# A change to a kernel

A Trainium2 kernel in raw Bass. Each change is traced through the code before it is run; then its result is given, and at the end why.

## The inputs

From the reference program:

~~~python
D_MODEL = 1024
BATCH = 1
SEQ = 1024
DEPTH = 1
DEC_BATCH = 8
DEC_SEQ = 8
PAST_LEN = 1024
PAGE_SIZE = 128
HEAD_DIM = 64
RWKV_HEADS = 4
RWKV_W = RWKV_HEADS * HEAD_DIM
W_LORA = 32
A_LORA = 32
G_LORA = 64
RWKV_PROJ = 3 * RWKV_W + W_LORA + A_LORA + G_LORA
GN_EPS = 64e-5
GMLP_GROUPS = 4
GMLP_W = GMLP_GROUPS * HEAD_DIM
CHUNK = 128
LN_EPS = 1e-5
SB_HEADS = 8
SB_W = SB_HEADS * HEAD_DIM
Q_BLOCK = 128
SB_BIAS_INIT = -6.0
D_MIX = RWKV_W + GMLP_W + SB_W
P_TOTAL = RWKV_PROJ + 2 * GMLP_W + 3 * SB_W
N_GROUPS = 4
EXPERTS_PER_GROUP = 4
N_EXPERTS = N_GROUPS * EXPERTS_PER_GROUP
TOP_K = 2
D_EXPERT = 256
N_MOD = 6
RMS_EPS = 1e-6
kernel_name = "hymba_rwkv7_gmlp_stickbreak_hmoe_step"
~~~

The reference program's inputs, by name, type and shape:

~~~text
x_prompt: float32 [1, 1024, 1024]
x_sample: float32 [8, 8, 1024]
cache_k: float32 [1, 80, 128, 8, 64]
cache_v: float32 [1, 80, 128, 8, 64]
page_table: int32 [8, 8]
state_rwkv: float32 [1, 8, 4, 64, 64]
state_rwkv_shift: float32 [1, 8, 896]
c_prompt: float32 [1, 1024]
c_sample: float32 [8, 1024]
norm1_g: float32 [1, 1024]
norm2_g: float32 [1, 1024]
w_mod: float32 [1, 1024, 6144]
b_mod: float32 [1, 6144]
w_in: float32 [1, 1024, 2944]
rwkv_mu: float32 [1, 896]
rwkv_w0: float32 [1, 256]
rwkv_w_up: float32 [1, 32, 256]
rwkv_a0: float32 [1, 256]
rwkv_a_up: float32 [1, 32, 256]
rwkv_g_up: float32 [1, 64, 256]
rwkv_k_k: float32 [1, 256]
rwkv_k_a: float32 [1, 256]
rwkv_r_k: float32 [1, 4, 64]
rwkv_ln_g: float32 [1, 256]
rwkv_ln_b: float32 [1, 256]
gmlp_ln_g: float32 [1, 256]
gmlp_ln_b: float32 [1, 256]
gmlp_ws: float32 [1, 4, 128, 128]
gmlp_bs: float32 [1, 4, 128]
sb_bias: float32 [1, 8]
w_out: float32 [1, 1024, 1024]
router_g_w: float32 [1, 1024, 4]
router_g_b: float32 [1, 4]
router_e_w: float32 [1, 1024, 16]
router_e_b: float32 [1, 16]
exp_wg: float32 [1, 16, 1024, 256]
exp_wu: float32 [1, 16, 1024, 256]
exp_wd: float32 [1, 16, 256, 1024]
final_g: float32 [1024]
~~~

## The kernel

This version passes the check below. Parts that the changes do not touch are left out, as marked.

~~~python
from contextlib import ExitStack
import numpy as np
import concourse.bass as bass
from concourse import mybir
F32 = mybir.dt.float32
I32 = mybir.dt.int32
U32 = mybir.dt.uint32
ALU = mybir.AluOpType
ACT = mybir.ActivationFunctionType
AXX = mybir.AxisListType.X
P = 128
D = 1024
KT = D // P
SEQ, SB, ST = 1024, 8, 8
NS = SB * ST
TOK = SEQ + NS
NT = SEQ // P
COLS = ((0, 512), (512, 1024), (1024, TOK))
HD = 64
# ... lines 20 to 23 left out
SBW, SH = 512, 8
OG = RPROJ
OQ = OG + 2 * GW
# ... lines 27 to 34 left out
def each(eng, n, body, unroll=2):
    full = n // unroll
    if full > 1:
        with eng.Fori(0, full) as i:
            for u in range(unroll):
                body(i * unroll + u, u, i)
    else:
        for t in range(full * unroll):
            body(t, t % unroll, t // unroll)
    for t in range(full * unroll, n):
        body(t, t % unroll, t // unroll)
# ... lines 46 to 60 left out
def wait_apart(eng, sem, value, passed):
    eng.wait_ge(sem, value)
    eng.sem_inc(passed, 1)
# ... lines 64 to 74 left out
    def sb(self, name, shape, dt=F32):
        return self.ctx.enter_context(self.nc.sbuf_tensor(f"{self.name}_{name}", shape, dt))
    def ps(self, name, shape, dt=F32):
        return self.ctx.enter_context(self.nc.psum_tensor(f"{self.name}_{name}", shape, dt))
# ... lines 79 to 84 left out
    ident, head_ones, neg_from, neg_ones = (keep[k] for k in ("ident", "head_ones", "neg_from", "neg_ones"))
# ... lines 86 to 89 left out
        for at, half in enumerate((0, HD)):
# ... lines 91 to 99 left out
        nc.gpsimd.affine_select(out=ident[:, :], in_=ident[:, :], compare_op=ALU.not_equal, fill=1.0,
                                base=0, pattern=[[-1, P]], channel_multiplier=1).then_inc(built, 1)
        nc.gpsimd.affine_select(out=neg_from[:, :], in_=neg_from[:, :], compare_op=ALU.is_ge, fill=0.0,
                                base=0, pattern=[[-1, P]], channel_multiplier=1).then_inc(built, 1)
# ... lines 104 to 116 left out
    hT, v_sb, v_g, R, c_T, ident = (keep[x_] for x_ in ("hT", "v_sb", "v_g", "R", "c_T", "ident"))
    MR, RING, QUADS = SB + 1, 4, P // MOD_M
    w_view = T["w_mod"].rearrange("(k p) n -> p k n", p=P)
# ... lines 120 to 126 left out
        w, bias = ph.sb("w", [P, RING, QUADS * MOD_COLS]), ph.sb("bias", [1, QUADS * MOD_COLS])
        x_own, junk = ph.sb("x_own", [P, 2, D]), ph.sb("junk", [P, 2, D])
        rows = ph.sb("sums", [P, MOD_COLS])
        gain_T, shift_T = ph.sb("gain_T", [P, KT, MR]), ph.sb("shift_T", [P, KT, MR])
        ss, ms, rt, rstd = (ph.sb(x_, [P, NT + 1]) for x_ in ("ss", "ms", "rt", "rstd"))
        ps_c, ps_mod = ph.ps("ps_c", [P, KT + 1, MR]), ph.ps("ps_mod", [P, MOD_COLS])
# ... lines 133 to 138 left out
        w_loaded = [ph.sem(f"w_loaded{u}") for u in range(RING)]
# ... lines 140 to 220 left out
                def turn(n):
                    m = rows_of(n)
                    pe.wait_ge(s["scaled"], n + 1)
                    if n >= 2:
                        pe.wait_ge(s["h_kept"], n - 1)
                    for k in range(KT):
                        last = nc.tensor.transpose(ps_h(n)[:, k, 0:m], x_of(n)[:, k * P:(k + 1) * P], ident[0:m, 0:m])
                    last.then_inc(s["turned"], 1)
# ... lines 229 to 312 left out
CLIP = 20.0
STEPS = 21
def rwkv_project(nc, T, keep):
    hT, R = keep["hT"], keep["R"]
    w_view = T["w_in"].rearrange("(k p) n -> p k n", p=P)
# ... lines 318 to 322 left out
        carried, carried_T = ph.sb("carried", [SB, RPROJ]), ph.sb("carried_T", [P, RF, SB])
        lasts, last_rows = ph.sb("lasts", [P, RF, SB + 1]), ph.sb("last_rows", [SB + 1, RF, P])
        ps = ph.ps("ps", [P, 2, 1536])
        ps_c, ps_l = ph.ps("ps_c", [P, RF, SB]), ps[0:SB + 1, 1, :]
# ... lines 327 to 330 left out
        w_loaded = [ph.sem(f"w_loaded{u}") for u in range(2)]
# ... lines 332 to 337 left out
                def load(n, u, r):
                    sp.wait_ge(projected, n + 1)
                    sp.dma_start(w[:, u, :, :], w_view[:, :, bass.ds(n * P, P)]).then_inc(w_loaded[u], 16)
# ... lines 341 to 351 left out
                    last = nc.tensor.transpose(ps_c[:, f, :], carried[:, f * P:(f + 1) * P], keep["ident"][0:SB, 0:SB])
                last.then_inc(carried_turned, 1)
                def project(n, u, r):
                    pe.wait_ge(w_loaded[u], r * 16 + 16)
                    pe.wait_ge(p_kept, n + 1)
                    for lo, hi in COLS:
                        for k in range(KT):
                            last = nc.tensor.matmul(ps[:, u, lo:hi], w[:, u, k, :], hT[:, k, lo:hi],
                                                    start=(k == 0), stop=(k == KT - 1))
                    last.then_inc(projected, 1)
# ... lines 362 to 364 left out
                    last = nc.tensor.transpose(ps_l[:, f * P:(f + 1) * P], lasts[:, f, :], keep["ident"][:, :])
# ... lines 366 to 407 left out
    masks, blocks, own, I2, ident = (keep[x_] for x_ in ("masks", "blocks", "own", "I2", "ident"))
# ... lines 409 to 414 left out
        step(nc.gpsimd.affine_select(out=ap, in_=ap, compare_op=op, fill=0.0, base=base, pattern=pattern,
                                     channel_multiplier=mult))
    for h in range(2):
        rows = slice(h * HD, h * HD + HD)
# ... lines 419 to 424 left out
        for ap, pattern in ((masks["s"][rows, :, :], [[0, 3], [-ST, SB], [0, ST]]), (own[rows, :], [[-ST, SB]])):
# ... lines 426 to 428 left out
        for x_ in "ps":
# ... lines 430 to 437 left out
    w_view = T["w_mod"].rearrange("(k p) n -> p k n", p=P)
# ... lines 439 to 444 left out
        cols = {x_: ph.sb(x_, [P, 2]) for x_ in ("w0", "a0", "k_k", "k_a", "r_k", "k_0")}
# ... lines 446 to 452 left out
        (loaded, masked, lora_in, w_up, a_up, g_up, w_sig, a_sig, g_kept, squared, sums, did) = (ph.sem(x_) for x_ in (
            "loaded", "masked", "lora_in", "w_up", "a_up", "g_up", "w_sig", "a_sig", "g_kept", "squared", "sums", "did"))
# ... lines 455 to 470 left out
                def load(i):
                    k, wide = i % KT, i // KT + 1
                    if i >= RING:
                        sp.wait_ge(mod_step, i - RING + 1)
                    sp.dma_start(w_mod[:, i % RING, :], w_view[:, k, wide * MOD_WIDE:(wide + 1) * MOD_WIDE]).then_inc(mod_loaded[i % RING], 16)
                def store(wide):
                    sp.wait_ge(mod_kept, wide + 1)
                    for j in range(QUADS):
                        at = (wide + 1) * MOD_WIDE + j * MOD_COLS
                        sp.dma_start(mod_rows[:, at:at + MOD_COLS], mod_sum[j * MOD_M:j * MOD_M + MR, wide, :]).then_inc(mod_stored, 16)
# ... lines 481 to 615 left out
def rwkv_chunks(nc, T, keep):
    gates, bonus = keep["rwkv_g"], keep["bonus"]
    R, B, mT, ends = keep["R"], keep["B"], keep["mT"], keep["ends"]
    head_ones = keep["head_ones"]
    TURNS = NT
    HALF = [slice(0, HD), slice(HD, P)]
# ... lines 622 to 624 left out
    with Phase(nc, "rc") as ph:
        RING = 3
# ... lines 627 to 634 left out
        S = ph.sb("S", [P, 2, 2, C])
# ... lines 636 to 654 left out
        with nc.Block() as block:
# ... lines 656 to 672 left out
            def _(pe):
# ... lines 674 to 730 left out
                def square(n, k):
                    L, N = pw[:, (k - 1) % RING, L_, :, :], pw[:, (k - 1) % RING, N_, :, :]
# ... lines 733 to 1033 left out
def gated_mlp(nc, T, keep):
    hT, mT, v_g, ident = keep["hT"], keep["mT"], keep["v_g"], keep["ident"]
    G = GG * NT
    parts = [(slice(0, P), slice(0, NT), G, 0), (slice(0, NS), slice(NT, NT + 1), GG, 1)]
    with Phase(nc, "gm") as ph:
# ... lines 1039 to 1052 left out
        def groups(t, part, size=None):
            rows, tiles, n, _ = part
            return t[rows, tiles, :].rearrange("p t (g c) -> p (t g) c", c=HD)
        with nc.Block() as block:
            @block.sync
            def _(sp):
# ... lines 1059 to 1061 left out
                for x_ in range(GG):
                    rows = slice(x_ % 2 * HD, x_ % 2 * HD + HD)
                    sp.dma_start(bs[rows, x_ // 2, :], T["gmlp_bs"][x_:x_ + 1, :].to_broadcast([HD, P])).then_inc(loaded, 16)
                    sp.dma_start(bs_s[rows, x_ // 2, :], T["gmlp_bs"][x_:x_ + 1, 0:ST].to_broadcast([HD, ST])).then_inc(loaded, 16)
# ... lines 1066 to 1073 left out
            def _(pool):
                nc.gpsimd.memset(ws_s[:, :, :], 0.0).then_inc(zeroed, 1)
                pool.wait_ge(loaded, 16 * (3 + 2 * GG + SB))
                nc.gpsimd.affine_select(out=ws[:, :, :], in_=ws[:, :, :], compare_op=ALU.is_ge, fill=0.0, base=0,
                                        pattern=[[0, GG], [-1, P]], channel_multiplier=1).then_inc(masked, 1)
                nc.gpsimd.affine_select(out=ws_s[:, :, :], in_=ws_s[:, :, :], compare_op=ALU.is_ge, fill=0.0, base=0,
                                        pattern=[[0, GG], [-1, NS]], channel_multiplier=1).then_inc(masked, 1)
            @block.tensor
            def _(pe):
# ... lines 1083 to 1099 left out
                for x_ in range(GG):
                    rows, cols = at(x_)
                    nc.tensor.matmul(ps_s[rows, x_ // 2 * NS:(x_ // 2 + 1) * NS], v_g[0:NS, NT, cols], ws_sT[:, x_, :],
                                     start=True, stop=True)
                for x_ in range(GG):
                    rows, cols = at(x_)
# ... lines 1106 to 1111 left out
            def _(act):
                for rows, tiles, _, _ in parts:
                    nc.scalar.activation(v_g[rows, tiles, :], v_g[rows, tiles, :], ACT.Gelu_apprx_tanh).then_inc(gelus, 1)
# ... lines 1115 to 1117 left out
                for f, ps in enumerate((ps_u, ps_u1)):
                    act.wait_ge(u_done, f + 1)
                    nc.scalar.activation(mT[:, 2 + f, :], ps[:, 0:TOK], ACT.Gelu_apprx_tanh).then_inc(u_kept, 1)
                act.wait_ge(turned, 1)
                nc.scalar.activation(wsT[:, :, :].rearrange("p g t -> p (g t)"), ps_s[:, :], ACT.Copy).then_inc(turned_kept, 1)
                nc.scalar.activation(ws_sT[:, :, :].rearrange("p g t -> p (g t)"), ps_u[0:NS, 0:GG * NS],
                                     ACT.Copy).then_inc(turned_kept, 1)
            @block.vector
            def _(dve):
# ... lines 1127 to 1131 left out
                for i, part in enumerate(parts):
                    rows, tiles, n, _ = part
# ... lines 1134 to 1138 left out
                    step(nc.vector.tensor_scalar(mean, mean, 1.0 / HD, None, ALU.mult))
                    step(nc.vector.tensor_tensor(v, v, bc(mean, 2, HD), ALU.subtract))
                    step(nc.vector.tensor_tensor(s, v, v, ALU.mult))
                    step(nc.vector.tensor_reduce(ms, s, axis=AXX, op=ALU.add))
                    step(nc.vector.tensor_scalar(ms, ms, 1.0 / HD, LN_EPS, ALU.mult, ALU.add))
                    dve.wait_ge(rooted, i + 1)
                    step(nc.vector.reciprocal(rt, rt))
                    step(nc.vector.tensor_tensor(v, v, bc(rt, 2, HD), ALU.mult))
                    t = v_g[rows, tiles, :]
                    dve.wait_ge(loaded, 16 * (3 + 2 * GG + SB))
                    step(nc.vector.tensor_tensor(t, t, bc(g[rows, :], 1, m_tiles), ALU.mult))
                    step(nc.vector.tensor_tensor(t, t, bc(b[rows, :], 1, m_tiles), ALU.add))
                assert count[0] == LN_STEPS
                dve.wait_ge(u_kept, 2)
                for f in range(2):
                    dve.wait_ge(mixes, f + 1)
                    step(nc.vector.tensor_tensor(mixed[:, f, 0:SEQ].rearrange("p (n t) -> p n t", n=NT),
                                                 ps_m[:, f, :].rearrange("p (n t) -> p n t", n=NT), bc(bs[:, f, :], 1, NT), ALU.add))
                    step(nc.vector.tensor_tensor(mixed[:, f, SEQ:].rearrange("p (n t) -> p n t", n=SB),
                                                 ps_s[:, f * NS:(f + 1) * NS].rearrange("p (n t) -> p n t", n=SB),
                                                 bc(bs_s[:, f, :], 1, SB), ALU.add))
# ... lines 1160 to 1193 stand in the diff
        def cols(b):
            return slice(of(b)[2], WT)
        def z_of(b):
            return ps_z[:, b // 2 % SLOTS, b % 2, cols(b)]
        def diagonal(b):
# ... lines 1199 to 1397 stand in the diff
    FT, HC = SBW // P, SH * ST
    TWO = 2 * ST
    GROUP = P // FT
    HALF = NPAGE // 2
    group = lambda f, n=GROUP: slice(f * GROUP, f * GROUP + n)
    used_rows = ident[:, :].rearrange("p (f c) -> p f c", f=FT)[:, :, 0:TWO]
    with Phase(nc, "sa") as ph:
        k, v = ph.sb("k", [P, 2, NPAGE, SBW]), ph.sb("v", [P, 2, NPAGE, SBW])
        table = ph.sb("table", [1, SB * NPAGE], I32)
        kt = ph.sb("kt", [P, 2, FT, HALF * P])
        q_all, q_seq = ph.sb("q_all", [P, SB, FT, GROUP]), ph.sb("q_seq", [P, 2, FT, GROUP])
        z_rows = ph.sb("z_rows", [P, 2, HALF * P])
        q2 = ph.sb("q2", [P, FT, SB, TWO])
        bias = ph.sb("bias", [P, SH])
        head_bias = ph.sb("head_bias", [P, SH, ST])
        bias2 = ph.sb("bias2", [P, SB, HC])
        mask, mask_n = ph.sb("mask", [NS, SB, ST]), ph.sb("mask_n", [NS, FT, SB, TWO])
# ... lines 1415 to 1418 left out
        zb, zc, sp_, suf, a_in, A = (ph.sb(x_, [P, 2, NPAGE, HC]) for x_ in ("zb", "zc", "sp", "suf", "a_in", "A"))
        ps_t, ps_z = ph.ps("ps_t", [P, 2, 512]), ph.ps("ps_z", [P, 2, NPAGE, HC])
        ps_y, ps_o = ph.ps("ps_y", [P, 512]), ph.ps("ps_o", [P, FT, TWO])
        ps_n, ps_c = ph.ps("ps_n", [P, FT, SB, TWO]), ph.ps("ps_c", [P, FT, SB, TWO])
        ps_r = [ps[:].rearrange("p f b c -> p (f b c)") for ps in (ps_n, ps_c)]
        names = ("bias_loaded did masked new_z new_clipped new_logs new_cum new_a q_ready turned kt_kept "
                 "rows_done z_rows_kept q_staged z_done z_read clipped logged sp_done suf_done cum_done a_in_done a_done values_done rows_kept y_new_done y_new_kept y_turned y_kept table_loaded passed stage_passed")
# ... lines 1426 to 1429 left out
        with nc.Block() as block:
            @block.sync
            def _(sp):
                sp.dma_start(table[:, :], T["page_table"]).then_inc(g["table_loaded"], 16)
                sp.dma_start(bias[:, :], T["sb_bias"].to_broadcast([P, SH])).then_inc(g["bias_loaded"], 16)
                sp.wait_ge(g["table_loaded"], 16)
                def load(b, u, r):
                    wait_apart(sp, g["turned"], b * NPAGE + NPAGE, g["passed"])
                    pages = [sp.value_load(table[0:1, bass.ds(b * NPAGE + n, 1)], min_val=0, max_val=79) for n in range(NPAGE)]
                    for n, page in enumerate(pages):
                        sp.dma_start(k[:, u, n, :], T["cache_k"][bass.ds(page, 1), :, :].squeeze(0)).then_inc(k_loaded[u], 16)
                    wait_apart(sp, g["values_done"], b + 1, g["passed"])
                    for n, page in enumerate(pages):
                        sp.dma_start(v[:, u, n, :], T["cache_v"][bass.ds(page, 1), :, :].squeeze(0)).then_inc(v_loaded[u], 16)
                each(sp, SB, load)
            @block.gpsimd
            def _(pool):
                nc.gpsimd.memset(mask[:, :, :], 1.0).then_inc(g["masked"], 1)
                pool.wait_ge(g["masked"], 1)
                nc.gpsimd.affine_select(out=mask[:, :, :], in_=mask[:, :, :], compare_op=ALU.is_gt, fill=0.0, base=0,
                                        pattern=[[ST, SB], [1, ST]], channel_multiplier=-1).then_inc(g["masked"], 1)
                pool.wait_ge(g["masked"], 2)
                nc.gpsimd.affine_select(out=mask[:, :, :], in_=mask[:, :, :], compare_op=ALU.is_ge, fill=0.0, base=0,
                                        pattern=[[-ST, SB], [0, ST]], channel_multiplier=1).then_inc(g["masked"], 1)
                def stage(b, u, r):
                    wait_apart(pool, g["rows_done"], 2 * b + 2, g["stage_passed"])
                    nc.gpsimd.tensor_copy(q_seq[:, u, :, :], q_all[:, bass.ds(b, 1), :, :].squeeze(1)).then_inc(g["q_staged"], 1)
# ... lines 1457 to 1460 left out
            def _(pe):
                pe.sem_inc(g["turned"], 2 * NPAGE)
                pe.sem_inc(g["rows_done"], 4)
                pe.sem_inc(g["cum_done"], 2)
                pe.sem_inc(g["values_done"], 2)
                pe.wait_ge(g["q_ready"], 3)
                for f in range(FT):
                    last = nc.tensor.matmul(ps_n[0:NS, f, :, :], ks[:, f, :], q2[:, f, :, :], start=(f == 0), stop=False,
                                            skip_group_check=True)
                last.then_inc(g["new_z"], 1)
                pe.wait_ge(g["new_logs"], 2)
                nc.tensor.matmul(flat(ps_n[0:NS]), neg_from[0:NS, 0:NS], flat(zn), start=False, stop=True,
                                 skip_group_check=True)
                nc.tensor.matmul(flat(ps_c), neg_ones[0:NS, :], flat(zn), start=True, stop=True).then_inc(g["new_cum"], 1)
# ... lines 1475 to 1480 left out
                def turn(b, u, r, half):
                    if half == 0:
                        pe.wait_ge(k_loaded[u], r * (16 * NPAGE) + 16 * NPAGE)
                    for n in range(half * HALF, (half + 1) * HALF):
                        pe.wait_ge(g["kt_kept"], b * NPAGE + n + 1)
                        for f in range(FT):
                            last = nc.tensor.transpose(ps_t[:, n % 2, f * P:(f + 1) * P], k[:, u, n, f * P:(f + 1) * P], ident[:, :])
                        last.then_inc(g["turned"], 1)
                def score(b, u, half):
                    pe.wait_ge(g["q_staged"], b + 1)
                    pe.wait_ge(g["kt_kept"], b * NPAGE + (half + 1) * HALF + 2)
# ... lines 1492 to 1504 left out
                def sums(b, u, r):
                    pe.wait_ge(g["sp_done"], b + 1)
                    nc.tensor.matmul(row(ps_z[:, u]), neg_from[:, :], row(sp_[:, u]), start=False, stop=False, skip_group_check=True)
                    pe.wait_ge(g["suf_done"], b * (NPAGE - 1) + NPAGE - 1 + 2)
                    nc.tensor.matmul(row(ps_z[:, u]), neg_ones[:, :], row(suf[:, u]), start=False, stop=True,
                                     skip_group_check=True).then_inc(g["cum_done"], 1)
# ... lines 1511 to 1552 left out
                act.sem_inc(g["a_done"], 2)
# ... lines 1554 to 1560 left out
                def keep_keys(b):
                    for n in range(NPAGE):
                        act.wait_ge(g["turned"], b * NPAGE + n + 1 + 2 * NPAGE)
                        half, at = n // HALF, n % HALF * P
                        if n % HALF == 0:
                            act.wait_ge(g["rows_done"], 2 * b + half + 3)
                        nc.scalar.activation(kt[:, half, :, at:at + P], ps_t[:, n % 2, :].rearrange("p (f s) -> p f s", f=FT),
                                             ACT.Copy).then_inc(g["kt_kept"], 1)
                def logs(b, u):
                    act.wait_ge(g["clipped"], b + 1)
                    z = row(zc[:, u])
                    nc.scalar.activation(z, z, ACT.Exp).then_inc(g["logged"], 1)
                    act.wait_ge(g["logged"], 2 * b + 1)
                    nc.scalar.activation(z, z, ACT.Ln, bias=1.0).then_inc(g["logged"], 1)
                def weights(b, u):
                    act.wait_ge(g["values_done"], b + 1)
                    act.wait_ge(g["a_in_done"], b + 3)
                    nc.scalar.activation(row(A[:, u]), row(a_in[:, u]), ACT.Exp).then_inc(g["a_done"], 1)
# ... lines 1579 to 1645 left out
                    nc.vector.tensor_tensor(row(sp_[:, u]), row(zb[:, u]), row(zc[:, u]), ALU.max).then_inc(g["sp_done"], 1)
# ... lines 1647 to 1687 left out
def out_project(nc, T, keep, mod_rows, h2_rows):
    mT, x1, logits, ident = keep["mT"], keep["x1"], keep["logits"], keep["ident"]
    NL = NGR + NE
# ... lines 1691 to 1701 left out
        ps_o, ps_h, ps_l = ph.ps("ps_o", [P, 2, D]), ph.ps("ps_h", [P, KT, P]), ph.ps("ps_l", [P, NL])
# ... lines 1703 to 1706 left out
        w_loaded = [ph.sem(f"w_loaded{x_}") for x_ in range(2)]
# ... lines 1708 to 1720 left out
                def store(n, u, r):
                    m = rows_of(n)
                    sp.wait_ge(s["h2_done"], n + 1)
                    sp.dma_start(h2_rows[bass.ds(n * P, m), :], h2[0:m, u, :]).then_inc(stored[u], 16)
# ... lines 1725 to 1752 left out
                def turn(n, u):
                    m = rows_of(n)
                    pe.wait_ge(s["h2_done"], n + 1)
                    pe.wait_ge(s["ht_kept"], n + 1)
                    for k in range(KT):
                        last = nc.tensor.transpose(ps_h[:, k, 0:m], h2[0:m, u, k * P:(k + 1) * P], ident[0:m, 0:m])
                    last.then_inc(s["turned"], 1)
# ... lines 1760 to 1843 left out
def route(nc, T, keep, slot_token):
    logits, slots, gates, neg_ones = keep["logits"], keep["slots"], keep["gates"], keep["neg_ones"]
    N, EG = NT + 1, NE // NGR
# ... lines 1847 to 1849 left out
        before = ph.sb("before", [P, P])
# ... lines 1851 to 1860 left out
        run = ph.sb("run", [P, N * 2 + 1, NE])
        tiles, first = ph.sb("tiles", [P, NE]), ph.sb("first", [P, NE])
# ... lines 1863 to 1980 left out
def experts(nc, T, keep, h2_rows, slot_token, slot_rows):
    ident, unit_expert = keep["ident"], keep["expert"]
    FK, ROUNDS = DE // P, EU // 2
    HALVES = [slice(0, UNIT), slice(UNIT, P)]
# ... lines 1985 to 1995 left out
        here = ph.sb("here", [UNIT, 2], U32)
# ... lines 1997 to 2024 left out
                    def load(e):
                        for x_, name in enumerate(("exp_wg", "exp_wu")):
                            sp.dma_start(w1[:, u, x_, :, :],
                                         T[name][bass.ds(e, 1), :, :].squeeze(0).rearrange("(p k) f -> p k f", k=KT)).then_inc(w1_loaded[u], 16)
# ... lines 2029 to 2031 left out
                    def load(e):
                        sp.dma_start(wd[:, u, :, :], T["exp_wd"][bass.ds(e, 1), :, :].squeeze(0).rearrange("(p k) d -> p k d", k=FK)
                                     ).then_inc(wd_loaded[u], 16)
# ... lines 2035 to 2064 left out
                    nc.gpsimd.tensor_copy(here[:, u:u + 1], token[:, bass.ds(unit_of(u, r, last), 1)]).then_inc(s["here"], 1)
# ... lines 2066 to 2083 left out
                def turn(i, u, r):
                    pe.wait_ge(gathered[u], r * 16 + 16)
                    wait_apart(pe, s["x_kept"], i + 1, s["turn_passed"])
                    for k in range(KT):
                        final = nc.tensor.transpose(ps_x[:, k, :], x[:, u, :].rearrange("t (p k) -> t k p", k=KT)[:, k, :], ident[0:UNIT, 0:UNIT])
                    final.then_inc(s["turned"], 1)
# ... lines 2090 to 2202 left out
        final, squares = ph.sb("final", [P, D]), ph.sb("squares", [P, D])
# ... lines 2204 to 2288 left out
    keep = {}
# ... lines 2290 to 2295 left out
        keep["mT"] = whole.sb("mT", [P, KT, TOK])
# ... lines 2297 to 2302 left out
                keep["v_new"] = kv.sb("v_new", [NS, SBW])
                keep["qs"] = kv.sb("qs", [P, SH // 2, NS])
                keep["ks"] = kv.sb("ks", [P, SH // 2, NS])
                with Phase(nc, "mix") as mix:
                    keep["hT"] = mix.sb("hT", [P, KT, TOK])
                    keep["v_sb"] = mix.sb("v_sb", [P, NT + 1, SBW])
# ... lines 2309 to 2351 left out
    arrays, T = {}, {}
# ... lines 2353 to 2356 left out
        T[name] = nc.dram_tensor(f"in_{name}", a.shape, mybir.dt.from_np(a.dtype), kind="ExternalInput").ap()
    for name, shape, _ in OUTPUTS:
        T[name] = nc.dram_tensor(f"out_{name}", shape, F32, kind="ExternalOutput").ap()
# ... lines 2360 to 2370 left out
~~~

## The check

Each version is built for the chip and then run in the instruction-level simulator with its race detector on. The run must end, and the outputs must be finite and agree with the reference within bounds. A version can fail by a data race, a semaphore race, a deadlock, NaN or inf, wrong values, a read of memory that it has not written, or a refusal by the build. The simulator fills memory that was never written with NaN and refuses most reads of bytes that still belong to an earlier tile.

## Change 1, to the kernel above

~~~diff
--- before.py
+++ after.py
@@ -1160,34 +1160,35 @@
                     step(nc.vector.tensor_tensor(mT[:, 2 + f, :], mT[:, 2 + f, :], mixed[:, f, :], ALU.mult))
 def attention(nc, T, keep):
     hT, mT, v_sb, v_new, qs, ks = (keep[x_] for x_ in ("hT", "mT", "v_sb", "v_new", "qs", "ks"))
-    ident, neg_from, neg_ones = keep["ident"], keep["neg_from"], keep["neg_ones"]
+    ident, neg_from = keep["ident"], keep["neg_from"]
     w_view = T["w_in"].rearrange("(k p) n -> p k n", p=P)
     WT, TT = 512, 512 // P
+    THIRDS = ((0, 363), (363, 726), (726, TOK))
     steps = []
     for run in range(SEQ // WT):
         tiles = list(range(TT * run + TT - 1, -1, -1))
         lows = [max(0, s - TT * run) * P for s in tiles]
         for s, lo, before in zip(tiles, lows, [WT, *lows]):
             steps.append((run, s, lo, before, s == tiles[0], s == tiles[-1]))
-    NST, NR = len(steps), SEQ // WT
+    NST, NR, PAIRS = len(steps), SEQ // WT, SH // 2
     NB = 2 * NST
     SLOTS, BUF = 3, 4
+    QK_PARTS, TOK_PARTS = 8, 3
     HALVES = [slice(0, HD), slice(HD, P)]
+    LAST = slice(P - 32, P)
     with Phase(nc, "at") as ph:
         w = ph.sb("w", [P, 2, KT, P])
         qk = ph.sb("qk", [P, 2, SEQ])
         k_tok = ph.sb("k_tok", [P, NT + 1, P])
-        v_pair = ph.sb("v_pair", [P, NT, P])
-        k_s = ph.sb("k_s", [P, NS])
         bias = ph.sb("bias", [P, SH])
+        to_last = ph.sb("to_last", [P, 32])
         zc, sp_ = ph.sb("zc", [P, BUF, WT]), ph.sb("sp", [P, BUF, WT])
-        acc, A = ph.sb("acc", [P, 2, 2, WT]), ph.sb("A", [P, BUF, WT])
-        ps_z, ps_o = ph.ps("ps_z", [P, SLOTS, 2, WT]), ph.ps("ps_o", [P, NR, WT])
-        ps_q, ps_k = (ps_z[:, :, :, :].rearrange("p s h c -> p (s h c)")[:, x_ * 1536:(x_ + 1) * 1536] for x_ in range(2))
-        ps_t = ps_o[:, :, :].rearrange("p r c -> p (r c)")
-        ps_ts = ps_z[0:NS, SLOTS - 1, 1, 0:P]
-        names = ("bias_loaded w_loaded proj_done qk_kept ks_kept k_turned k_tok_kept k_stored z_done z_clipped exp_done "
-                 "ln_done sp_done sp_masked acc_done cum_done a_done a_masked av_done run_kept v_staged passed")
+        A = ph.sb("A", [P, BUF, WT])
+        ps_z, ps_o, ps_c = ph.ps("ps_z", [P, SLOTS, 2, WT]), ph.ps("ps_o", [P, WT]), ph.ps("ps_c", [P, WT])
+        third = lambda x_, c: ps_z[:, (3 * x_ + c) // 2, (3 * x_ + c) % 2, 0:THIRDS[c][1] - THIRDS[c][0]]
+        ps_ts = ps_z[0:NS, SLOTS - 1, 1, WT - P:WT]
+        names = ("bias_loaded w_loaded proj_done qk_kept k_turned k_tok_kept k_stored total_built z_done z_clipped exp_done "
+                 "ln_done sp_done sp_masked carried total_done cum_done a_done a_masked av_done run_kept")
         g = {x_: ph.sem(x_) for x_ in names.split()}
         def of(b):
             return steps[b // 2]
@@ -1199,199 +1200,226 @@
             return of(b)[1] >= TT * of(b)[0]
         n_diag = sum(diagonal(b) for b in range(NB))
         diag_before = [sum(diagonal(x_) for x_ in range(b)) for b in range(NB + 1)]
+        carried_before = [sum(not steps[x_][4] for x_ in range(i)) for i in range(NST + 1)]
+        totals_before = [sum(not steps[x_][5] for x_ in range(i)) for i in range(NST + 1)]
+        n_carried, n_totals = carried_before[NST], totals_before[NST]
         with nc.Block() as block:
             @block.sync
             def _(sp):
+                def store(j):
+                    sp.wait_ge(g["k_tok_kept"], TOK_PARTS * (j + 1))
+                    sp.dma_start(T["k_prompt"].rearrange("(n p) c -> p n c", p=P)[:, :, j * P:(j + 1) * P],
+                                 k_tok[:, 0:NT, :]).then_inc(g["k_stored"], 16)
+                    sp.dma_start(T["k_sample"][:, j * P:(j + 1) * P], k_tok[0:NS, NT, :]).then_inc(g["k_stored"], 16)
                 sp.dma_start(bias[:, :], T["sb_bias"].to_broadcast([P, SH])).then_inc(g["bias_loaded"], 16)
-                def load(j, u, r):
-                    wait_apart(sp, g["proj_done"], 2 * j + 2, g["passed"])
+                for j in range(PAIRS):
+                    if j:
+                        sp.wait_ge(g["proj_done"], 6 * j)
                     for x_ in range(2):
-                        sp.dma_start(w[:, x_, :, :], w_view[:, :, bass.ds(j * P + (OQ + x_ * SBW), P)]).then_inc(g["w_loaded"], 16)
-                    wait_apart(sp, g["k_tok_kept"], j + 2, g["passed"])
-                    sp.dma_start(T["k_prompt"].rearrange("(n p) c -> p n c", p=P)[:, :, bass.ds(j * P, P)],
-                                 k_tok[:, 0:NT, :]).then_inc(g["k_stored"], 16)
-                    sp.dma_start(T["k_sample"][:, bass.ds(j * P, P)], k_tok[0:NS, NT, :]).then_inc(g["k_stored"], 16)
-                each(sp, SH // 2, load, 1)
-                sp.wait_ge(g["k_stored"], 32 + SH // 2 * 32)
+                        at = OQ + x_ * SBW + j * P
+                        sp.dma_start(w[:, x_, :, :], w_view[:, :, at:at + P]).then_inc(g["w_loaded"], 16)
+                    if j:
+                        store(j - 1)
+                store(PAIRS - 1)
+                sp.wait_ge(g["k_stored"], PAIRS * 32)
                 sp.wait_ge(keep["v_stored"], 32)
             @block.gpsimd
             def _(pool):
-                def turn(j, u, r):
-                    pool.wait_ge(g["qk_kept"], 4 * j + 4)
-                    nc.gpsimd.tensor_copy(ks[:, bass.ds(j, 1), :].squeeze(1), k_s[:, :]).then_inc(g["ks_kept"], 1)
-                    pool.wait_ge(g["av_done"], j * NB + 1)
-                    nc.gpsimd.tensor_copy(v_pair[:, :, :], v_sb[:, 0:NT, bass.ds(j * P, P)]).then_inc(g["v_staged"], 1)
-                    def mask(t, b, done):
-                        lo = of(b)[2]
-                        nc.gpsimd.affine_select(out=t[:, b % BUF, lo:lo + P], in_=t[:, b % BUF, lo:lo + P],
-                                                compare_op=ALU.is_gt, fill=0.0, base=0, pattern=[[1, P]],
-                                                channel_multiplier=-1).then_inc(done, 1)
+                nc.gpsimd.memset(to_last[:, 0:31], 0.0).then_inc(g["total_built"], 1)
+                nc.gpsimd.memset(to_last[:, 31:32], 1.0).then_inc(g["total_built"], 1)
+                nc.gpsimd.tensor_copy(v_new[:, :], v_sb[0:NS, NT, :])
+                def mask(t, b, done):
+                    lo = of(b)[2]
+                    nc.gpsimd.affine_select(out=t[:, b % BUF, lo:lo + P], in_=t[:, b % BUF, lo:lo + P],
+                                            compare_op=ALU.is_gt, fill=0.0, base=0, pattern=[[1, P]],
+                                            channel_multiplier=-1).then_inc(done, 1)
+                for j in range(PAIRS):
                     for i in range(NST + 2):
                         for b in (2 * i - 4, 2 * i - 3):
                             if b >= 0 and diagonal(b):
-                                wait_apart(pool, g["a_done"], j * NB + b + 2, g["passed"])
+                                pool.wait_ge(g["a_done"], j * NB + b + 1)
                                 mask(A, b, g["a_masked"])
                         for b in (2 * i, 2 * i + 1):
                             if b < NB and diagonal(b):
-                                wait_apart(pool, g["sp_done"], j * NB + b + 1, g["passed"])
+                                pool.wait_ge(g["sp_done"], j * NB + b + 1)
                                 mask(sp_, b, g["sp_masked"])
-                nc.gpsimd.tensor_copy(v_new[:, :], v_sb[0:NS, NT, :])
-                pool.sem_inc(g["k_stored"], 32)
-                pool.sem_inc(g["ks_kept"], 1)
-                pool.sem_inc(g["av_done"], 1)
-                each(pool, SH // 2, turn, 1)
             @block.tensor
             def _(pe):
-                pe.sem_inc(g["proj_done"], 2)
-                def turn(j, u, r):
-                    pe.wait_ge(g["w_loaded"], j * 32 + 32)
-                    pe.wait_ge(g["a_done"], j * NB + 1)
-                    for x_, ps in ((0, ps_q), (1, ps_k)):
-                        for lo, hi in COLS:
-                            for k in range(KT):
-                                last = nc.tensor.matmul(ps[:, lo:hi], w[:, x_, k, :], hT[:, k, lo:hi],
-                                                        start=(k == 0), stop=(k == KT - 1))
-                        last.then_inc(g["proj_done"], 1)
-                    pe.wait_ge(g["qk_kept"], j * 4 + 4)
-                    pe.wait_ge(g["run_kept"], j * NR + 1)
-                    for n in range(NT):
-                        nc.tensor.transpose(ps_t[:, n * P:(n + 1) * P], qk[:, 1, n * P:(n + 1) * P], ident[:, :])
-                    nc.tensor.transpose(ps_ts, k_s[:, :], ident[:, :]).then_inc(g["k_turned"], 1)
-                    def scores(i):
-                        run, s, lo, _, _, _ = steps[i]
-                        if i >= SLOTS:
-                            pe.wait_ge(g["a_done"], j * NB + 2 * (i - SLOTS) + 3)
-                        elif i == SLOTS - 1:
-                            pe.wait_ge(g["k_tok_kept"], j + 2)
-                        for h, rows in enumerate(HALVES):
-                            nc.tensor.matmul(z_of(2 * i + h), qk[rows, 1, s * P:(s + 1) * P],
-                                             qk[rows, 0, run * WT + lo:run * WT + WT], start=True, stop=False,
-                                             skip_group_check=True).then_inc(g["z_done"], 1)
-                    def sums(b):
-                        _, _, _, before, first, _ = of(b)
-                        if diagonal(b):
-                            pe.wait_ge(g["sp_masked"], j * n_diag + diag_before[b + 1])
-                        pe.wait_ge(g["sp_done"], j * NB + b + 1)
-                        last = nc.tensor.matmul(z_of(b), neg_from[:, :], sp_[:, b % BUF, cols(b)], start=False, stop=first,
-                                                skip_group_check=True)
-                        if not first:
-                            pe.wait_ge(g["acc_done"], j * NB + b - 1)
-                            last = nc.tensor.matmul(ps_z[:, b // 2 % SLOTS, b % 2, before:], neg_ones[:, :],
-                                                    acc[:, b % 2, b // 2 % 2, before:], start=False, stop=True,
-                                                    skip_group_check=True)
-                        last.then_inc(g["cum_done"], 1)
-                    def values(i):
-                        run, s, lo, _, first, final = steps[i]
-                        if diagonal(2 * i):
-                            pe.wait_ge(g["a_masked"], j * n_diag + diag_before[2 * i + 2])
-                        pe.wait_ge(g["a_done"], j * NB + 2 * i + 3)
-                        if first:
-                            pe.wait_ge(g["k_tok_kept"], j + 2)
-                            pe.wait_ge(g["v_staged"], j + 1)
-                        for h, rows in enumerate(HALVES):
-                            nc.tensor.matmul(ps_o[rows, run, lo:WT], v_pair[:, s, rows], A[:, (2 * i + h) % BUF, lo:WT],
-                                             start=first, stop=final, skip_group_check=True).then_inc(g["av_done"], 1)
+                def project(j, x_, c):
+                    lo, hi = THIRDS[c]
+                    slot = (3 * x_ + c) // 2
+                    if x_ == 0 and c == 0:
+                        pe.wait_ge(g["w_loaded"], (j + 1) * 32)
+                    if j:
+                        pe.wait_ge(g["a_done"], (j - 1) * NB + 2 * (NST - SLOTS + slot) + 2)
+                    for k in range(KT):
+                        last = nc.tensor.matmul(third(x_, c), w[:, x_, k, :], hT[:, k, lo:hi], start=(k == 0), stop=(k == KT - 1))
+                    last.then_inc(g["proj_done"], 1)
+                def turn_keys(j, tiles):
+                    for n in tiles:
+                        nc.tensor.transpose((ps_o, ps_c)[n // TT][:, n % TT * P:n % TT * P + P], qk[:, 1, n * P:(n + 1) * P],
+                                            ident[:, :]).then_inc(g["k_turned"], 1)
+                def scores(j, i):
+                    run, s, lo, _, _, _ = steps[i]
+                    if i >= SLOTS:
+                        pe.wait_ge(g["a_done"], j * NB + 2 * (i - SLOTS) + 2)
+                    elif i == SLOTS - 1:
+                        pe.wait_ge(g["k_tok_kept"], TOK_PARTS * (j + 1))
+                    for h, rows in enumerate(HALVES):
+                        nc.tensor.matmul(z_of(2 * i + h), qk[rows, 1, s * P:(s + 1) * P],
+                                         qk[rows, 0, run * WT + lo:run * WT + WT], start=True, stop=False,
+                                         skip_group_check=True).then_inc(g["z_done"], 1)
+                def ready(j, b):
+                    if diagonal(b):
+                        pe.wait_ge(g["sp_masked"], j * n_diag + diag_before[b + 1])
+                    pe.wait_ge(g["sp_done"], j * NB + b + 1)
+                    if not of(b)[4]:
+                        pe.wait_ge(g["carried"], 2 * (j * n_carried + carried_before[b // 2]) + b % 2 + 1)
+                def totals(j, i):
+                    if steps[i][5]:
+                        return
+                    if i == 0:
+                        pe.wait_ge(g["k_tok_kept"], TOK_PARTS * (j + 1))
+                    for h in range(2):
+                        ready(j, 2 * i + h)
+                    for h in range(2):
+                        b = 2 * i + h
+                        last = nc.tensor.matmul(ps_c[32 * h:32 * h + 32, cols(b)], to_last[:, :], sp_[:, b % BUF, cols(b)],
+                                                start=True, stop=True, skip_group_check=True)
+                    last.then_inc(g["total_done"], 1)
+                def sums(j, i):
+                    for b in (2 * i, 2 * i + 1):
+                        ready(j, b)
+                        nc.tensor.matmul(z_of(b), neg_from[:, :], sp_[:, b % BUF, cols(b)], start=False, stop=True,
+                                         skip_group_check=True).then_inc(g["cum_done"], 1)
+                def values(j, i):
+                    run, s, lo, _, first, final = steps[i]
+                    if diagonal(2 * i):
+                        pe.wait_ge(g["a_masked"], j * n_diag + diag_before[2 * i + 2])
+                    pe.wait_ge(g["a_done"], j * NB + 2 * i + 2)
+                    if first:
+                        pe.wait_ge(g["k_tok_kept"], TOK_PARTS * (j + 1))
+                        if j or run:
+                            pe.wait_ge(g["run_kept"], j * NR + run)
+                    for h, rows in enumerate(HALVES):
+                        at = j * P + h * HD
+                        nc.tensor.matmul(ps_o[rows, lo:WT], v_sb[:, s, at:at + HD], A[:, (2 * i + h) % BUF, lo:WT],
+                                         start=first, stop=final, skip_group_check=True).then_inc(g["av_done"], 1)
+                project(0, 0, 0)
+                pe.wait_ge(g["total_built"], 2)
+                for j in range(PAIRS):
+                    project(j, 0, 1)
+                    project(j, 0, 2)
+                    project(j, 1, 0)
+                    project(j, 1, 1)
+                    pe.wait_ge(g["qk_kept"], QK_PARTS * j + 5)
+                    if j:
+                        pe.wait_ge(g["run_kept"], j * NR)
+                    turn_keys(j, range(0, 2))
+                    project(j, 1, 2)
+                    pe.wait_ge(g["qk_kept"], QK_PARTS * j + 6)
+                    turn_keys(j, range(2, 5))
                     for i in range(NST + 3):
+                        if i < NST:
+                            scores(j, i)
+                        if i == 1:
+                            pe.wait_ge(g["qk_kept"], QK_PARTS * (j + 1))
+                            turn_keys(j, range(5, NT))
+                            nc.tensor.transpose(ps_ts, ks[:, j, :], ident[:, :]).then_inc(g["k_turned"], 1)
                         if 2 <= i < NST + 2:
-                            sums(2 * i - 4)
-                            sums(2 * i - 3)
+                            totals(j, i - 2)
+                            sums(j, i - 2)
+                        if i == NST + 1 and j + 1 < PAIRS:
+                            project(j + 1, 0, 0)
                         if i >= 3:
-                            values(i - 3)
-                        if i < NST:
-                            scores(i)
-                each(pe, SH // 2, turn, 1)
+                            values(j, i - 3)
             @block.scalar
             def _(act):
-                act.sem_inc(g["a_done"], 1)
-                act.sem_inc(g["k_tok_kept"], 1)
                 act.wait_ge(g["bias_loaded"], 16)
                 nc.scalar.preload_act_table_set("natural_log_exp_and_others")
-                def turn(j, u, r):
-                    act.wait_ge(g["proj_done"], 2 * j + 3)
-                    nc.scalar.activation(qk[:, 0, :], ps_q[:, 0:SEQ], ACT.Copy, scale=HD ** -0.5).then_inc(g["qk_kept"], 1)
-                    nc.scalar.activation(qs[:, bass.ds(j, 1), :].squeeze(1), ps_q[:, SEQ:TOK], ACT.Copy,
-                                         scale=HD ** -0.5).then_inc(g["qk_kept"], 1)
-                    act.wait_ge(g["proj_done"], 2 * j + 4)
-                    nc.scalar.activation(qk[:, 1, :], ps_k[:, 0:SEQ], ACT.Copy).then_inc(g["qk_kept"], 1)
-                    act.wait_ge(g["ks_kept"], j + 1)
-                    nc.scalar.activation(k_s[:, :], ps_k[:, SEQ:TOK], ACT.Copy).then_inc(g["qk_kept"], 1)
-                    act.wait_ge(g["k_turned"], j + 1)
-                    act.wait_ge(g["k_stored"], j * 32 + 32)
-                    nc.scalar.activation(k_tok[:, 0:NT, :].rearrange("p n c -> p (n c)"), ps_t, ACT.Copy)
-                    nc.scalar.activation(k_tok[0:NS, NT, :], ps_ts, ACT.Copy).then_inc(g["k_tok_kept"], 1)
-                    head = lambda b: bias[:, bass.ds(j * 2 + b % 2, 1)]
-                    def logs(b):
-                        act.wait_ge(g["z_clipped"], j * NB + b + 1)
-                        z = zc[:, b % BUF, cols(b)]
-                        nc.scalar.activation(z, z, ACT.Exp).then_inc(g["exp_done"], 1)
-                        act.wait_ge(g["exp_done"], j * NB + b + 1)
-                        nc.scalar.activation(z, z, ACT.Ln, bias=1.0).then_inc(g["ln_done"], 1)
-                    def weights(b):
-                        if b >= BUF:
-                            act.wait_ge(g["av_done"], j * NB + b - BUF + 2)
-                        wait_apart(act, g["cum_done"], j * NB + b + 1, g["passed"])
-                        nc.scalar.activation(A[:, b % BUF, cols(b)], z_of(b), ACT.Exp, bias=head(b)).then_inc(g["a_done"], 1)
+                def kept(out, in_, scale=1.0):
+                    nc.scalar.activation(out, in_, ACT.Copy, scale=scale).then_inc(g["qk_kept"], 1)
+                def logs(j, b):
+                    act.wait_ge(g["z_clipped"], j * NB + b + 1)
+                    z = zc[:, b % BUF, cols(b)]
+                    nc.scalar.activation(z, z, ACT.Exp).then_inc(g["exp_done"], 1)
+                    act.wait_ge(g["exp_done"], j * NB + b + 1)
+                    nc.scalar.activation(z, z, ACT.Ln, bias=1.0).then_inc(g["ln_done"], 1)
+                def weights(j, b):
+                    if j * NB + b >= BUF:
+                        act.wait_ge(g["av_done"], j * NB + b - BUF + 1)
+                    act.wait_ge(g["cum_done"], j * NB + b + 1)
+                    head = 2 * j + b % 2
+                    nc.scalar.activation(A[:, b % BUF, cols(b)], z_of(b), ACT.Exp,
+                                         bias=bias[:, head:head + 1]).then_inc(g["a_done"], 1)
+                def keep_keys(j, half):
+                    act.wait_ge(g["k_turned"], (NT + 1) * j + TT * (half + 1))
+                    if j and half == 0:
+                        act.wait_ge(g["k_stored"], j * 32)
+                    nc.scalar.activation(k_tok[:, TT * half:TT * half + TT, :].rearrange("p n c -> p (n c)"),
+                                         (ps_o, ps_c)[half][:, :], ACT.Copy).then_inc(g["k_tok_kept"], 1)
+                for j in range(PAIRS):
+                    lo = THIRDS[2][0]
+                    for x_, scale in enumerate((HD ** -0.5, 1.0)):
+                        for c in range(3):
+                            act.wait_ge(g["proj_done"], 6 * j + 3 * x_ + c + 1)
+                            hi = min(THIRDS[c][1], SEQ)
+                            kept(qk[:, x_, THIRDS[c][0]:hi], third(x_, c)[:, 0:hi - THIRDS[c][0]], scale)
+                        kept((qs, ks)[x_][:, j, :], third(x_, 2)[:, SEQ - lo:TOK - lo], scale)
+                    keep_keys(j, 0)
                     for i in range(NST + 2):
+                        if i == 1:
+                            keep_keys(j, 1)
+                            act.wait_ge(g["k_turned"], (NT + 1) * (j + 1))
+                            nc.scalar.activation(k_tok[0:NS, NT, :], ps_ts, ACT.Copy).then_inc(g["k_tok_kept"], 1)
                         if i >= 2:
-                            weights(2 * i - 4)
-                            weights(2 * i - 3)
+                            weights(j, 2 * i - 4)
+                            weights(j, 2 * i - 3)
                         if i < NST:
-                            logs(2 * i)
-                            logs(2 * i + 1)
-                each(act, SH // 2, turn, 1)
+                            logs(j, 2 * i)
+                            logs(j, 2 * i + 1)
             @block.vector
             def _(dve):
-                dve.sem_inc(g["run_kept"], 1)
                 dve.wait_ge(g["bias_loaded"], 16)
-                def turn(j, u, r):
-                    head = lambda b: bias[:, bass.ds(j * 2 + b % 2, 1)]
-                    def clip(b):
-                        dve.wait_ge(g["z_done"], j * NB + b + 1)
-                        nc.vector.tensor_scalar(zc[:, b % BUF, cols(b)], z_of(b), head(b), CLIP,
-                                                ALU.add, ALU.min).then_inc(g["z_clipped"], 1)
-                    def softplus(b):
-                        dve.wait_ge(g["ln_done"], j * NB + b + 1)
-                        if b >= BUF:
-                            dve.wait_ge(g["cum_done"], j * NB + b - BUF + 1)
-                        nc.vector.scalar_tensor_tensor(sp_[:, b % BUF, cols(b)], z_of(b), head(b),
-                                                       zc[:, b % BUF, cols(b)], ALU.add, ALU.max).then_inc(g["sp_done"], 1)
-                    def add_up(b):
-                        _, _, lo, before, first, final = of(b)
-                        if diagonal(b):
-                            dve.wait_ge(g["sp_masked"], j * n_diag + diag_before[b + 1])
-                        else:
-                            dve.wait_ge(g["sp_done"], j * NB + b + 1)
-                        if b >= 2:
-                            dve.wait_ge(g["acc_done"], j * NB + b - 1)
-                            dve.wait_ge(g["cum_done"], j * NB + b - 1)
-                        if final:
-                            dve.sem_inc(g["acc_done"], 1)
-                            return
-                        here, there = acc[:, b % 2, b // 2 % 2, :], acc[:, b % 2, (b // 2 + 1) % 2, :]
-                        sp = sp_[:, b % BUF, :]
-                        if lo < before:
-                            last = nc.vector.tensor_copy(there[:, lo:before], sp[:, lo:before])
-                        if not first:
-                            last = nc.vector.tensor_tensor(there[:, before:], here[:, before:], sp[:, before:], ALU.add)
-                        last.then_inc(g["acc_done"], 1)
-                    def keep_run(run):
-                        end = max(i for i in range(NST) if steps[i][0] == run)
-                        dve.wait_ge(g["av_done"], j * NB + 2 * end + 3)
-                        nc.vector.tensor_copy(mT[:, bass.ds(j + KT - SBW // P, 1), run * WT:(run + 1) * WT].squeeze(1),
-                                              ps_o[:, run, :]).then_inc(g["run_kept"], 1)
+                def clip(j, b):
+                    dve.wait_ge(g["z_done"], j * NB + b + 1)
+                    if j * NB + b >= BUF:
+                        dve.wait_ge(g["sp_done"], j * NB + b - BUF + 1)
+                    head = 2 * j + b % 2
+                    nc.vector.tensor_scalar(zc[:, b % BUF, cols(b)], z_of(b), bias[:, head:head + 1], CLIP,
+                                            ALU.add, ALU.min).then_inc(g["z_clipped"], 1)
+                def softplus(j, b):
+                    dve.wait_ge(g["ln_done"], j * NB + b + 1)
+                    if j * NB + b >= BUF:
+                        dve.wait_ge(g["cum_done"], j * NB + b - BUF + 1)
+                    head = 2 * j + b % 2
+                    nc.vector.scalar_tensor_tensor(sp_[:, b % BUF, cols(b)], z_of(b), bias[:, head:head + 1],
+                                                   zc[:, b % BUF, cols(b)], ALU.add, ALU.max).then_inc(g["sp_done"], 1)
+                def carry(j, i):
+                    _, _, _, before, first, _ = steps[i]
+                    if first:
+                        return
+                    dve.wait_ge(g["total_done"], j * n_totals + totals_before[i])
+                    for h in range(2):
+                        b = 2 * i + h
+                        dve.wait_ge(g["sp_done"], j * NB + b + 1)
+                        there = sp_[LAST, b % BUF, before:]
+                        nc.vector.tensor_tensor(there, there, ps_c[32 * h:32 * h + 32, before:], ALU.add).then_inc(g["carried"], 1)
+                def keep_run(j, run):
+                    end = max(i for i in range(NST) if steps[i][0] == run)
+                    dve.wait_ge(g["av_done"], j * NB + 2 * end + 2)
+                    nc.vector.tensor_copy(mT[:, j + KT - SBW // P, run * WT:(run + 1) * WT], ps_o[:, :]).then_inc(g["run_kept"], 1)
+                for j in range(PAIRS):
                     for i in range(NST + 3):
                         if i < NST:
-                            clip(2 * i)
-                            clip(2 * i + 1)
+                            clip(j, 2 * i)
+                            clip(j, 2 * i + 1)
                         if 1 <= i <= NST:
-                            add_up(2 * i - 2)
-                            add_up(2 * i - 1)
-                        if i < NST:
-                            softplus(2 * i)
-                            softplus(2 * i + 1)
+                            softplus(j, 2 * i - 2)
+                            softplus(j, 2 * i - 1)
+                            carry(j, i - 1)
                         if i >= 3 and steps[i - 3][5]:
-                            keep_run(steps[i - 3][0])
-                each(dve, SH // 2, turn, 1)
+                            keep_run(j, steps[i - 3][0])
 def sampled_attention(nc, T, keep):
     mT, v_new, qs, ks = keep["mT"], keep["v_new"], keep["qs"], keep["ks"]
     ident, neg_from, neg_ones = keep["ident"], keep["neg_from"], keep["neg_ones"]
~~~

### Trace

**Step 1. The diff in order.**
- Set-up: local `neg_ones`, `v_pair`, `k_s` and `acc` go. `THIRDS`, `to_last [P,32]`, `LAST` = partitions 96:128 and `ps_c` come; `ps_o` shrinks to one bank.
- Counts: `carried_before` and `totals_before` are new, and the loops over `j` become plain Python loops.
- SP: loads of `w`, with `store` one pair late.
- Pool: `to_last`, the `v_new` copy, masks on `sp_` and `A`.
- PE: `project`, `turn_keys`, `scores`, `totals`, `sums`, `values`; the starting increments go.
- ACT: `kept`, `keep_keys`, `logs`, `weights`.
- DVE: `clip`, `softplus` one step late, `carry`, `keep_run`.

**Step 2. Constants.** Run 0 has tiles 3..0 with lows 384, 256, 128, 0. Run 1 has tiles 7..0 with lows 384, 256, 128, 0, 0, 0, 0, 0. So NST=12, NB=24, NR=2. Diagonal steps are 0..7, so `n_diag`=16. Non-first and non-final steps number 10 each. PSUM is 6+1+1 = 8 banks, exactly full. SBUF shrinks.

**Step 3. Is the new sum right?** `to_last` has ones only in column 31, so the matmul puts the column sum of `sp_` in row 32h+31 and zeros in the other 31 rows. `carry` adds these 32 rows to partitions 96:128, so only row 127 changes. `neg_from` keeps p - m >= 0, so row 127 reaches every output row m. The next total includes the carried amount, hence accumulates. This equals the removed `acc` product.

Columns: totals(i) writes `lo_i:`, and carry(i+1) reads `before:` = `lo_i:`. Step 1 reads 384:512, step 3 reads 128:512, step 8 reads 0:512, all written. At steps 0 and 4 carry returns.

**Step 4. Operand rules.** `carry` has one SBUF input at partition 96 and one PSUM input at 0 or 32. The Trainium skill's vector page ties its hang and the refusal to SBUF inputs starting in different quadrants; here only one input is in SBUF. Output partitions 32h:32h+32 are whole quadrants, and M=32 fits. `start=True` clears bits only in that quadrant, and each product is complete in itself. Thirds are 363, 363 and 362 columns, each within one bank.

**Step 5. Do mask and carry meet in `sp_`?** Pool masks `lo:lo+P`; DVE adds at `before:`, and on diagonal non-first steps before = lo+128. These are disjoint columns. DVE waits for `sp_done` b+1 before its add. PE's `ready` waits for both `sp_masked` and `carried`. Step 3: `carried_before[3]`=2, waits 5 and 6; carries 1, 2, 3 give exactly 6. Step 11: `carried_before`=9, waits 19 and 20. Pair 1, step 1: 2·10+1 = 21. They agree.

**Step 6. `ps_c` reuse.** totals(i) calls `ready` for both heads before either matmul, so both DVE reads of the bank are over. Step 4 is first and waits for no carry; could it overwrite what carry(3) reads? sums(3) comes earlier on PE and waited for both carries of step 3. For the next pair, tile 4 is transposed into `ps_c`; sums(11) had already waited for the last carries. ACT's read in `keep_keys(j, 1)` precedes totals(j,0) through `k_tok_kept` 3(j+1). `total_done`: carry(3) waits 3, carry(5) waits 4 (steps 0,1,2,4), and pair 1's carry(1) waits 11. All right.

**Step 7. Thirds in `ps_z`.** Index 3x+c gives banks 0..5. For j>0 `project` waits for `a_done` of step 9, 10 or 11 by slot: counts 20, 22 and 24 in the earlier pair. Those are the last users of slots 0, 1 and 2. scores(j,0) takes banks 0 and 1 and scores(j,1) takes banks 2 and 3 after `qk_kept` 8j+6; those banks' reads are increments 1 to 5. `ps_ts` shares bank 5 with the last third: columns 384:512 against 0:362, and the transpose waits for 8(j+1), after ACT's last read. scores(j,2) then waits for all three `k_tok_kept`.

**Step 8. Are keys present?** Count 5 gives columns 0:363, enough for tiles 0,1. Count 6 gives 0:726, enough for tiles 2..4 ending at 640. Tiles 5..7 and `ks` wait for 8. Scores 0 and 1 use tiles 3 and 2. Next-pair writes of `qk` follow `proj_done`; the TensorE page says matmuls complete in program order, so scores(j-1,11) has finished reading.

**Step 9. `ps_o` in one bank.** Transposes wait for `run_kept` 2j. values(0) waits for `k_tok_kept`, and values(4) for `run_kept` 2j+1. `keep_run` waits for `av_done` 8 or 24 within the pair. The first value product starts at column 384; wider ones find cleared bits and overwrite, while old columns accumulate. Different heads use different quadrants.

**Step 10. Rings of four.** 24 is a multiple of 4, so slots continue across pairs. `softplus` waits for `cum_done` of b-4; totals of that step was issued before that product, so it is also complete. `clip` waits for `sp_done` of b-4, the last `zc` reader. `weights` waits for `av_done` of b-4, behind `a_masked`.

**Step 11. Can the engines block in a ring?** PE iteration i: scores(i) needs ACT iteration i-1; totals(i-2) needs DVE iteration i-1; values(i-3) needs ACT i-1 and Pool i-1. DVE i needs scores(i), logs(i-1) and totals(i-2), all issued by PE before values(i-3). ACT i needs sums(i-2), values(i-4) and clip(i).

At i=7, values(4) waits for `run_kept` 1, set at the end of DVE iteration 6 after values(3), which ends PE iteration 6. At i=13, project(j+1,0,0) needs `a_done` of step 9, which needs only values(7), plus the new `w`. SP issues that load after `proj_done` 6(j+1), and its preceding store(j-1) needs only earlier work. At i=1, ACT's second `keep_keys` needs PE's transposes, which depend only on `qk_kept` already sent. No cycle appears.

**Step 12. DMA and start-up.** `w` is overwritten only after all six projections. `w_loaded` goes 32 at a time with no load in flight from a previous pair. ACT waits for `k_stored` 32j before overwriting `k_tok`, so two stores' counts never mix; SP finally waits for 128. `to_last` is complete at `total_built` 2. `v_sb` is read directly, as the deleted `v_pair` copy read it; its writer is in an earlier, unprinted phase.

**Step 13. Weighing.** No failing count, address or order was found. The riskiest new access is `carry`'s read of `ps_c` and in-place add to `sp_`. It is closed by the `total_done` wait on one side and, on the other, by `pe.wait_ge(g["carried"], ...)` in `ready`, called for both heads before `totals` writes. What remains is an unseen builder objection to the mixed start partitions. The forecast is a pass.

Verdict before the run: it passes the check (chance of passing: 88 in 100).

### Result

The version passed the check. It also gave the right result on a Trainium2 chip.

## Why change 1 passed

A near version failed with a data race:

~~~text
RaceCondition: Single-core race (core 0)
WRITE(at_zc) without proper synchronization with prior op READ(at_zc) which is DVE instruction #116, but this WRITE is only synchronized with DVE instructions through #113.
[cut]
~~~

From that version to this one:

~~~diff
--- before.py
+++ after.py
@@ -1384,4 +1384,6 @@
                 def clip(j, b):
                     dve.wait_ge(g["z_done"], j * NB + b + 1)
+                    if j * NB + b >= BUF:
+                        dve.wait_ge(g["sp_done"], j * NB + b - BUF + 1)
                     head = 2 * j + b % 2
                     nc.vector.tensor_scalar(zc[:, b % BUF, cols(b)], z_of(b), bias[:, head:head + 1], CLIP,
~~~

The place that could most easily have broken is the reuse of `zc`. `clip(j, b)` overwrites slot `b % BUF`, which `softplus` of b-4 reads on the same DVE queue. The line that keeps it right is `dve.wait_ge(g["sp_done"], j * NB + b - BUF + 1)`.

The near version lacks only that wait. Its message names a WRITE of `at_zc` after a READ by DVE instruction #116, with synchronization only through #113. The pair is likely `clip` at b=4 or 5 against `softplus` at b=0 or 1: both reads are issued in iteration 1, `carry(j, 0)` returns at `if first:` before any wait, and `z_done` for step 2 does not depend on them. For later non-first steps, `carry` waits for `sp_done` itself.

In the kernel before the change, `add_up` ran between that read and the overwrite, and it waited for `sp_masked` or `sp_done` before its `final` return, so first steps were covered too. The change removed `add_up` and moved `softplus` one iteration later.

The deciding rule, from the message, is that queue order on DVE does not order a write after an earlier read; a wait or an explicit drain must. The skill pages measure stale data for same-engine read-after-write, not for this write-after-read.

The trace in hindsight. Step 10 decided it: "`clip` waits for `sp_done` of b-4, the last `zc` reader". It closes the risk in one clause and does not say that `carry` returns without waiting at steps 0 and 4, so that this wait is indispensable. Step 13 ranks the `ps_c` access as riskiest; the near version broke at `zc`.

Step 11 is false in "`a_done` of step 9, which needs only values(7)": `weights` also waits for `cum_done`, 20 in pair 0 for b=19. There is still no cycle, since sums(9) is issued earlier on PE. The same step lists logs(i-1) among the work "all issued by PE", but `logs` runs on ACT, in its iteration i-1; that does not close a cycle either.

Step 12 rests on a left-out writer of `v_sb`. The result settles that, and the doubt about the builder and mixed start partitions.

To carry over. When a change removes a block of same-engine work or delays a ring's reader, list the waits that went with it, and check each slot overwrite for a semaphore wait on its last reader, including trips where a helper returns early.
